# A change to a kernel

A Trainium2 kernel in Tile. Each change is traced through the code before it is run; then its result is given, and at the end why.

## The inputs

From the reference program:

~~~python
D_MODEL = 1024
BATCH = 1
SEQ = 128
DEPTH = 2
DEC_BATCH = 1
DEC_SEQ = 512
PAST_LEN = 128
GRID_W = 64
D_MIX = D_MODEL
MIX_W = D_MIX // 4
CHUNK = 128
EPS = 1e-6
SSD_HEAD_DIM = 64
SSD_HEADS = MIX_W // SSD_HEAD_DIM
SSD_GROUPS = 2
SSD_STATE = 64
SSD_CONV = 4
SSD_XBC = MIX_W + 2 * SSD_GROUPS * SSD_STATE
SSD_COLS = MIX_W + SSD_XBC + 2 * SSD_HEADS
RET_HEADS = 4
RET_HEAD_DIM = MIX_W // RET_HEADS
ROPE_BASE = 10000.0
RET_COLS = 4 * MIX_W
S5_GROUP_CH = 16
S5_GROUPS = MIX_W // S5_GROUP_CH
S5_STATE = 64
S5_COLS = MIX_W
LRU_BLOCKS = 4
LRU_BLOCK = MIX_W // LRU_BLOCKS
LRU_CONV = 4
LRU_C = 8.0
LRU_COLS = 2 * MIX_W
IN_COLS = SSD_COLS + RET_COLS + S5_COLS + LRU_COLS
D_FF = ((8 * D_MODEL // 3 + 127) // 128) * 128
FFN_CONV = 3
kernel_name = 'hybrid_diffusion_parallel_ssm_step'
_first_inputs = setup_inputs
_narrow_inputs = setup_inputs
~~~

The reference program's inputs, by name, type and shape:

~~~text
x_prompt: float32 [1, 128, 1024]
x_sample: float32 [1, 512, 1024]
state_ssd: float32 [1, 2, 2, 4, 64, 64]
state_ret: float32 [1, 2, 2, 4, 64, 64]
state_s5: float32 [1, 2, 2, 16, 64, 2]
state_lru: float32 [1, 2, 2, 256]
c: float32 [1, 1024]
c_ctx: float32 [1024]
norm1_w: float32 [2, 1024]
norm2_w: float32 [2, 1024]
mod_w: float32 [2, 1024, 6144]
mod_b: float32 [2, 6144]
w_in: float32 [2, 1024, 2568]
ssd_conv_w: float32 [2, 4, 512]
ssd_conv_b: float32 [2, 512]
ssd_dt_bias: float32 [2, 2, 4]
ssd_a_log: float32 [2, 2, 4]
ssd_d: float32 [2, 4]
ssd_norm_w: float32 [2, 256]
ret_gn_w: float32 [2, 256]
s5_lam_re: float32 [2, 2, 16, 64]
s5_lam_im: float32 [2, 2, 16, 64]
s5_log_step: float32 [2, 2, 16]
s5_b_re: float32 [2, 16, 64, 16]
s5_b_im: float32 [2, 16, 64, 16]
s5_c_re: float32 [2, 16, 16, 64]
s5_c_im: float32 [2, 16, 16, 64]
s5_d: float32 [2, 256]
s5_glu_w: float32 [2, 256, 512]
lru_conv_w: float32 [2, 4, 256]
lru_conv_b: float32 [2, 256]
lru_wa: float32 [2, 2, 4, 64, 64]
lru_ba: float32 [2, 2, 4, 64]
lru_wx: float32 [2, 2, 4, 64, 64]
lru_bx: float32 [2, 2, 4, 64]
lru_lambda: float32 [2, 2, 256]
w_out: float32 [2, 1024, 1024]
ffn_w_up: float32 [2, 1024, 5632]
ffn_conv_w: float32 [2, 3, 2816]
ffn_conv_b: float32 [2, 2816]
ffn_w_down: float32 [2, 2816, 1024]
final_norm_w: float32 [1024]
~~~

## The kernel

This version passes the check below. Parts that the changes do not touch are left out, as marked.

~~~python
from contextlib import ExitStack
import numpy as np
import concourse.bass as bass
import concourse.tile as tile
from concourse import mybir
from concourse._compat import with_exitstack
F32 = mybir.dt.float32
F32R = mybir.dt.float32r
I32 = mybir.dt.int32
AF = mybir.ActivationFunctionType
ALU = mybir.AluOpType
PSUM = bass.MemoryType.PSUM
DRAM = bass.MemoryType.DRAM
P = 128
NT = 640
PGW = 648
PGB = 656
P0, S0 = 2, 133
EPS = 1e-6
L = 2
HALF = ((0, 320), (320, 320))
HO = (1, 0)
SEG = (((0, 128, P0), (128, 192, S0)), ((0, 320, S0 + 192),))
CSEG = (((0, 128, 1), (128, 192, 0)), ((0, 320, 0),))
GRP = (6, 6, 6, 4)
NF = 22
TB = 81
SK = 2
PB = "b"
EXTRA = ''
TBA = 1
PCP = 1
TSC = 1
TSZ = 1
TSR = 1
LB = 1
FPS = 2
MR = 'C'
ORDER = ("s5 gb lru lru gb ssd ssd z lru ssd z ret ret ssd ret ssd ret ret ret ret",
         "s5 ssd gb lru ssd lru gb z lru ssd z ret ssd ret ret ssd ret ret ret ret")
RAWS = 5
SPLITS = 5
_PAR = [
    ("norm1", 8), ("norm2", 8), ("mod_b", 48), ("scw", 16), ("scb", 4), ("dtb", 8), ("alog", 8),
    ("sd", 2), ("snw", 2), ("gnw", 2), ("lre", 16), ("lim", 16), ("lst", 16), ("s5i", 32),
    ("lcw", 8), ("lcb", 2), ("lba", 4), ("lbx", 4), ("lam", 4), ("lri", 4), ("fcw", 66), ("fcb", 22),
]
PAR = {}
_o = 0
for _n, _w in _PAR:
    PAR[_n] = (_o, _w)
    _o += _w
NPAR = _o
_CST = [
    ("idn", 128), ("ones", 128), ("triU", 128), ("triL", 128), ("cen", 128), ("j64", 128),
    ("rdec", 512), ("rrow", 512), ("rtail", 8), ("rcd", 4),
]
CST = {}
_o = 0
for _n, _w in _CST:
    CST[_n] = (_o, _w)
    _o += _w
NCST = _o
@with_exitstack
def hybrid_kernel(ctx: ExitStack, tc: tile.TileContext, I, O, dbg=None):
    nc = tc.nc
    fresh, last = {}, {}
    hold = [None, None]
    sec = ["start"]
    class Eng:
        def __init__(self, e):
            self.e = e
        def __getattr__(self, name):
            f = getattr(self.e, name)
            def call(*a, **k):
                r = f(*a, **k)
                if dbg is not None and hasattr(r, "ins"):
                    dbg[r.ins.name] = sec[0]
                out = a[0] if a else k.get("out", k.get("out_ap"))
                tag = fresh.pop(out.tensor.name, None)
                ins = r.ins
                order = mybir.DependencyInfo(mybir.DependencyClass.NoSync, mybir.DependencyReason.SCHED_ONLY)
                if tag is not None:
                    if tag in last:
                        tc.add_manual_dep(ins, last[tag], order, reason="tiles in order")
                    last[tag] = ins.name
                if hold[0] is not None:
                    tc.add_manual_dep(ins, hold[0], order, reason="after")
# ... lines 89 to 91 left out
    V, G, A, T, SP = Eng(nc.vector), Eng(nc.gpsimd), Eng(nc.scalar), Eng(nc.tensor), Eng(nc.sync)
    def pool(name, bufs=1, **kw):
        return ctx.enter_context(tc.tile_pool(name=name, bufs=bufs, **kw))
# ... lines 95 to 100 left out
    PAGES = {"A": 12, "B": 12, "C": 12, "Ya": 2, "Yb": 2, "Yc": 2, "Yd": 2, "H": 16}
    if EXTRA:
        PAGES[EXTRA] += 1
    BANKS = {"mm": 3, "a": 1, "b": 2, "c": 1, "mod": 1}
    def page(tag, dt=F32, name="pg"):
        t = pgp.tile([P, PGB if tag == "B" else PGW], dt, tag=tag, name=name, bufs=PAGES[tag])
        fresh[t.tensor.name] = tag
        return t
    def paged(tag, shape, name, dt=F32):
        n = int(np.prod(shape))
        t = page(tag, dt, name)[:, :n]
        if len(shape) == 1:
            return t
        names = "abcd"[:len(shape)]
        return t.rearrange(f"p ({' '.join(names)}) -> p {' '.join(names)}", **dict(zip(names[1:], shape[1:])))
    def bank(tag):
        t = psp.tile([P, 512], F32, tag=tag, name=tag, bufs=BANKS[tag])
        fresh[t.tensor.name] = tag
        return t
    def r2f(ap):
        return ap.bitcast(F32)
    ct = cst.tile([P, NCST], F32, name="ct")
    ret0 = CST["rdec"][0]
    def load_consts(part):
        w = slice(0, ret0) if part == 0 else slice(ret0, NCST)
        SP.dma_start(ct[:, w], I["cst"][:, w])
    def C(name):
        o, w = CST[name]
        return ct[:, o:o + w]
    glob = cst.tile([P, 24], F32, name="glob")
    SP.dma_start(glob, I["glob"])
    par = [cst.tile([P, NPAR], F32, name=f"par{l}") for l in range(L)]
    SP.dma_start(par[0], I["par"][0])
    c_eps = cst.tile([P, 1], F32, name="c_eps")
    V.memset(c_eps, EPS)
    c_tiny = cst.tile([P, 1], F32, name="c_tiny")
    V.memset(c_tiny, 1e-30)
    idn = C("idn")
    def pr(l, name, i=0, n=None):
        o, w = PAR[name]
        return par[l][:, o + i:o + (w if n is None else i + n)]
    x = [None] * 8
    xd = [drm.tile([8, P, NT], F32, name=f"xd{l}") for l in range(L)]
    def load_x(l):
        for k in range(8):
            x[k] = page("B", name="x")[:, :NT]
            SP.dma_start(x[k], I["x"][k] if l == 0 else xd[l][k])
    lo_eng = [G, V]
    lo_i = [0]
    def wsplit(ap, n, cut=512, le=None, tag=None):
        out = []
        for c0 in range(0, n, cut):
            w = min(cut, n - c0)
            raw = wp.tile([P, 512], F32, tag="raw", name="raw", bufs=RAWS)
            SP.dma_start(raw[:, :w], ap[:, c0:c0 + w])
            if tag:
                hi, lo = page(tag, F32R, "whi")[:, :512], page(tag, F32R, "wlo")[:, :512]
            else:
                hi = wp.tile([P, 512], F32R, tag="hi", name="hi", bufs=SPLITS)
                lo = wp.tile([P, 512], F32R, tag="lo", name="lo", bufs=SPLITS)
            A.copy(hi[:, :w], raw[:, :w])
            lo_i[0] += 1
            (le or lo_eng[lo_i[0] % len(lo_eng)]).tensor_tensor(lo[:, :w], raw[:, :w], r2f(hi[:, :w]), op=ALU.subtract)
            out.append((c0, c0 + w, hi, lo))
        return out
    def split(src, hi, lo, eng=None):
        A.copy(hi, src)
        (eng or G).tensor_tensor(lo, src, r2f(hi), op=ALU.subtract)
    def mm3(ps, wh, wl, mh, ml, first, last):
        T.matmul(ps, wh, mh, start=first, stop=False)
        T.matmul(ps, wh, ml, start=False, stop=False)
        T.matmul(ps, wl, mh, start=False, stop=last)
    def col_tile(w, act, nk=8, width=128, halves=(0, 1), col=None, ks=None, out=None):
        col = col or (lambda k: k * width)
        some = ks or range(nk)
        old = sec[0]
        sec[0] = old + "*"
        out = [out] if out is not None else [bank("mm") for _ in halves]
        for c0, c1, hi, lo in w:
            ks = [k for k in some if c0 <= col(k) < c1]
            for ps, h in zip(out, halves):
                o, n = HALF[h]
                for k in ks:
                    c = slice(col(k) - c0, col(k) - c0 + width)
                    mm3(ps[:width, :n], hi[:, c], lo[:, c], act[k][0][:, o:o + n], act[k][1][:, o:o + n],
                        k == 0, k == nk - 1)
        sec[0] = old
        return out
    def first_tiles(units, act, steps=None):
        ws = [wsplit(u, 1024, le=G) for u in units]
        out = [[None, None] for _ in ws]
        for ks in steps or ():
            for h in HO:
                for i, (w, o) in enumerate(zip(ws, out)):
                    if o[h] is None:
                        o[h] = bank("a" if i and h == HO[1] else "mm")
                    col_tile(w, act, halves=(h,), ks=ks, out=o[h])
        if steps:
# ... lines 199 to 203 left out
    s4 = cst.tile([P, 8, 32], F32, name="s4")
    G.memset(s4, 0.0)
    A.activation(s4[:, :, 0:2], glob[:, 8:24].rearrange("p (k c) -> p k c", c=2), AF.Silu)
    mod0 = cst.tile([P, 2, 8, 2], F32, name="mod0")
    modT = [[mod0[:, c] if l == 0 and c < 2 else cst.tile([P, 8, 2], F32, name=f"mod{l}_{c}") for c in range(6)]
            for l in range(L)]
    def mod_turn(ps):
        rows = smp.tile([P, 512], F32, tag="modtt", name="modtt")[:, 0:256]
        A.copy(rows, ps[:, 0:256])
        for i in range(2):
            T.transpose(ps[:, 256 + 128 * i:384 + 128 * i], rows[:, 128 * i:128 * i + 128], idn)
        return ps[:, 256:512]
    def mod_first(q):
        ps = bank("mod")
# ... lines 218 to 226 left out
        src = mod_turn(ps).rearrange("p (k j r) -> p j k r", k=2, j=4)[:, :, :, 0:2]
        ks = slice(2 * q, 2 * q + 2)
        V.tensor_tensor(mod0[:, :, ks], src[:, 0:2],
                        pr(0, "mod_b", 0, 16).rearrange("p (c k) -> p c k", c=2)[:, :, ks].unsqueeze(3).to_broadcast(
# ... lines 231 to 233 left out
    def mod_units(l, c, pages):
        ps = bank("mod")
        after = mybir.DependencyInfo(mybir.DependencyClass.Sync, mybir.DependencyReason.DATA)
        n = 2 if pages == "B" else 1
        for k0 in range(0, 8, n):
            raws = [page(pages, name="mraw")[:, :512] for _ in range(2 * n)]
            dmas = [SP.dma_start(raws[i], I["mod_w"][l, c, k0 + i // 2, :, 512 * (i % 2):512 * (i % 2) + 512])
                    for i in range(2 * n)]
            for j in range(4 * n):
                k, b = k0 + j // 4, j % 4
                mm = T.matmul(ps[32 * b:32 * b + 32, 0:256], s4[:, k, :], raws[j // 2][:, 256 * (j % 2):256 * (j % 2) + 256],
                              start=k == 0, stop=k == 7, tile_position=(0, 32 * b))
                if j // 2 < 2 * n - 1:
                    tc.add_manual_dep(mm.ins, dmas[-1].ins.name, after, reason="all at a time")
            if k < 7:
                yield
        src = mod_turn(ps).rearrange("p (i j r) -> p j i r", i=2, j=4)[:, :, :, 0:2]
        V.tensor_tensor(modT[l][c].rearrange("p (j i) r -> p j i r", i=2), src,
                        pr(l, "mod_b", c * 8, 8).rearrange("p (j i) -> p j i", i=2).unsqueeze(3).to_broadcast([P, 4, 2, 2]),
                        op=ALU.add)
        yield
    fill = []
    def mod_queue(l, chunks, pages):
        for c in chunks:
            fill.append(mod_units(l, c, pages))
    fcount = [0]
    def filler(n=1, skip=False):
        if skip:
            fcount[0] += 1
            if fcount[0] % SK:
                return
        old = sec[0]
        sec[0] = "mod"
        while n and fill:
            try:
                next(fill[0])
                n -= 1
            except StopIteration:
                fill.pop(0)
        sec[0] = old
    def drain():
        while fill:
            filler()
    amul = [[cst.tile([P, 8, 2], F32, name=f"am{l}_{i}") for i in range(2)] for l in range(L)]
    def mod_scale(l, i, ks=slice(0, 8)):
        nw = pr(l, "norm1" if i == 0 else "norm2")[:, ks]
        am = amul[l][i][:, ks]
        V.scalar_tensor_tensor(am, modT[l][1 + 3 * i][:, ks], 1.0,
                               nw.unsqueeze(2).to_broadcast([P, ks.stop - ks.start, 2]), op0=ALU.add, op1=ALU.mult)
        V.tensor_scalar(am, am, -0.5, None, op0=ALU.mult)
    def rsqrt_of(ms, q, p, out):
        A.activation(q, ms, AF.Abs_reciprocal_sqrt, bias=c_eps)
        V.scalar_tensor_tensor(p, ms, EPS, q, op0=ALU.add, op1=ALU.mult)
        V.tensor_tensor(p, p, q, op=ALU.mult)
        V.scalar_tensor_tensor(out, p, -3.0, q, op0=ALU.add, op1=ALU.mult)
    class Norm:
        def __init__(self):
            self.acc = page("Ya", name="nacc")
            self.rs = page("Ya", name="nrs")
        def add(self, k, h, tag="mod", tail=False):
            o, n = HALF[h]
            acc = self.acc[:, o:o + n]
# ... lines 296 to 300 left out
            if k < 7 or h == HO[0]:
                (G if k in (1, 3, 5) and not tail else V).tensor_tensor(acc, acc, sq, op=ALU.add)
            if k < 7:
                return
            ps = bank(tag)[:, :n]
            T.matmul(ps, C("ones"), acc, start=True, stop=h == HO[0])
            if h == HO[1]:
                T.matmul(ps, C("ones"), sq, start=False, stop=True)
            rsqrt_of(ps, acc, sq, self.rs[:, o:o + n])
        def first(self):
            pss = [bank("b")[:, :HALF[h][1]] for h in HO]
            for k in range(8):
                for ps, h in zip(pss, HO):
                    o, n = HALF[h]
                    sq = page("Yb", name="nsq")[:, :n]
                    A.activation(sq, x[k][:, o:o + n], AF.Square, scale=1.0 / 32.0)
                    T.matmul(ps, C("ones"), sq, start=k == 0, stop=k == 7)
            for ps, h in zip(pss, HO):
                o, n = HALF[h]
                rsqrt_of(ps, self.acc[:, o:o + n], page("Yb", name="nsq")[:, :n], self.rs[:, o:o + n])
        def apply(self, l, i, h, hh, ks=range(8)):
            am, sh = amul[l][i], modT[l][3 * i]
            o, n = HALF[h]
            for k in ks:
                t = page("Yc" if k % 4 < 2 else "Yd", name="nt")
                hi, lo = [v[:, o:o + n] for v in hh[k]]
                for a, w, c in CSEG[h]:
                    w = slice(a, a + w)
                    V.scalar_tensor_tensor(t[:, w], x[k][:, o:o + n][:, w], am[:, k, c:c + 1], self.rs[:, o:o + n][:, w],
                                           op0=ALU.mult, op1=ALU.mult)
                for a, w, c in CSEG[h]:
                    w = slice(a, a + w)
                    A.activation(hi[:, w], t[:, w], AF.Identity, bias=sh[:, k, c:c + 1])
                for a, w, c in CSEG[h]:
                    w = slice(a, a + w)
                    if k % 2:
                        A.activation(t[:, w], t[:, w], AF.Identity, bias=sh[:, k, c:c + 1])
                    else:
                        V.scalar_tensor_tensor(lo[:, w], t[:, w], sh[:, k, c:c + 1], r2f(hi[:, w]),
                                               op0=ALU.add, op1=ALU.subtract)
                if k % 2:
                    G.tensor_tensor(lo, t[:, :n], r2f(hi), op=ALU.subtract)
    def h_pages():
        return [(page("H", F32R, "hhi"), page("H", F32R, "hlo")) for _ in range(8)]
    def residual(m, h, ps, gate):
        o, n = HALF[h]
        for a, w, c in CSEG[h]:
            xs = x[m][:, o + a:o + a + w]
            V.scalar_tensor_tensor(xs, ps[:, a:a + w], gate[:, m, c:c + 1], xs, op0=ALU.mult, op1=ALU.add)
    def zero_pads(pg):
        G.memset(pg[:, 0:2], 0.0)
        G.memset(pg[:, 130:133], 0.0)
        G.memset(pg[:, 645:648], 0.0)
    EVP = 400
    def evac(pss, pg, rows=P):
        with tc.high_priority(EVP):
            for h in range(2):
                o, n = HALF[h]
                A.copy(pg[:rows, o:o + n], pss[h][:rows, :n])
    def evac_padded(pss, pg):
        zero_pads(pg)
        with tc.high_priority(EVP):
            for h in range(2):
                for a, w, d in SEG[h]:
                    A.copy(pg[:, d:d + w], pss[h][:, a:a + w])
    def conv(src, dst, w, b, left, ntap, act=True):
        n = 643
        for i in range(ntap):
            s = src[:, 2 + i - left:2 + i - left + n]
            d = dst[:, 2:2 + n]
            if i == 0 and act:
                A.activation(d, s, AF.Identity, scale=w[:, i:i + 1], bias=b)
            elif i == 0:
                V.tensor_scalar(d, s, w[:, i:i + 1], b, op0=ALU.mult, op1=ALU.add)
            else:
                V.scalar_tensor_tensor(d, s, w[:, i:i + 1], d, op0=ALU.mult, op1=ALU.add)
    cnt = {}
    def sm(shape, dt=F32):
        n = int(np.prod(shape))
        w, k = (16, 22) if n <= 16 else (32, 10) if n == 32 else (40, 12)
        cnt[w] = cnt.get(w, 0) + 1
        t = smp.tile([P, n], dt, tag=f"s{w}_{cnt[w] % k}", name="s")
        return t if len(shape) == 1 else t.rearrange("p (a b) -> p a b", b=shape[1])
    def s_tt(a, b, op, out=None):
        out = sm(a.shape[1:]) if out is None else out
        V.tensor_tensor(out, a, b, op=op)
        return out
    def s_ts(a, s0, op0, s1=None, op1=None, out=None, dt=F32):
        out = sm(a.shape[1:], dt) if out is None else out
        if op1 is None:
            V.tensor_scalar(out, a, s0, None, op0=op0)
        else:
            V.tensor_scalar(out, a, s0, s1, op0=op0, op1=op1)
        return out
    def s_stt(a, s, b, op0, op1, out=None):
        out = sm(a.shape[1:]) if out is None else out
        V.scalar_tensor_tensor(out, a, s, b, op0=op0, op1=op1)
        return out
    M_, A_, S_ = ALU.mult, ALU.add, ALU.subtract
    MAGIC = 12582912.0
    def s_exp(xin, out=None):
        xc = s_ts(xin, 88.0, ALU.min, -87.0, ALU.max)
        k = s_ts(xc, 1.4426950408889634, M_, MAGIC, A_)
        s_ts(k, MAGIC, S_, out=k)
        r = s_stt(k, -0.693359375, xc, M_, A_, out=xc)
        s_stt(k, 2.12194440e-4, r, M_, A_, out=r)
        p = s_ts(r, 1.0 / 5040.0, M_)
        for c in (1.0 / 720, 1.0 / 120, 1.0 / 24, 1.0 / 6, 0.5, 1.0):
            p = s_stt(p, c, r, A_, M_, out=p)
        p = s_ts(p, 1.0, A_, out=p)
        e = s_ts(k, 127.0, A_, 8388608.0, M_, dt=I32)
        return s_tt(p, e.bitcast(F32), M_, out=out)
    def s_log1p(t, out=None):
        d = s_ts(t, 2.0, A_)
        V.reciprocal(d, d)
        s = s_tt(t, d, M_, out=d)
        s2 = s_tt(s, s, M_)
        p = s_ts(s2, 1.0 / 17, M_)
        for c in (1.0 / 15, 1.0 / 13, 1.0 / 11, 1.0 / 9, 1.0 / 7, 1.0 / 5, 1.0 / 3):
            p = s_stt(p, c, s2, A_, M_, out=p)
        p = s_stt(p, 1.0, s, A_, M_, out=p)
        return s_ts(p, 2.0, M_, out=out)
    def s_softplus(xin, sign=1.0, out=None):
        y = s_ts(xin, sign, M_)
        na = s_stt(y, -1.0, y, M_, ALU.min)
        e = s_exp(na, out=na)
        lg = s_log1p(e)
        return s_stt(y, 0.0, lg, ALU.max, A_, out=out)
    def s_cis(th, out):
# ... lines 430 to 449 left out
        g1 = s_ts(m, 0.5, ALU.is_ge)
# ... lines 451 to 453 left out
        s_tt(g1, g3, S_, out=sg[:, 0])
# ... lines 455 to 459 left out
        return s_tt(cs, sg, M_, out=out)
    def p_cmul(a, b, out, conj=False):
        t, u = sm([2, 16]), sm([2, 16])
        s_tt(a[:, 0:1].to_broadcast([P, 2, 16]), b, M_, out=t)
        s_tt(a[:, 1:2].to_broadcast([P, 2, 16]), b[:, ::-1], M_, out=u)
        s_tt(t[:, 0], u[:, 0], A_ if conj else S_, out=out[:, 0])
        if conj:
            s_tt(u[:, 1], t[:, 1], S_, out=out[:, 1])
        else:
            s_tt(t[:, 1], u[:, 1], A_, out=out[:, 1])
        return out
    def p_sq(a, out):
        t = s_tt(a, a, M_)
        s_stt(a[:, 0], 2.0, a[:, 1], M_, M_, out=out[:, 1])
        s_tt(t[:, 0], t[:, 1], S_, out=out[:, 0])
        return out
    s5d = []
    for l in range(L):
        s5d.append((drm.tile([8, P, 512], F32, name=f"wb{l}"), drm.tile([8, P, 512], F32, name=f"wc{l}"),
                    drm.tile([8, P, PGB], F32, name=f"tb{l}"), drm.tile([16, 16, 15, 16], F32, name=f"zz{l}")))
    s5x0 = [cst.tile([P, 16, 2, 2], F32, name=f"s5x0_{l}") for l in range(L)]
    s5ph = [cst.tile([P, 2, 16], F32, name=f"s5ph_{l}") for l in range(L)]
    DH = (slice(0, 64), slice(64, 128))
    def s5_prep(l):
        wb, wc, tb, zz = s5d[l]
        p1, p2, p3, pc = ("C", "C", "C", "C") if l else ("A", "B", "B", "Yc")
        def keep(name, shape):
            return smp.tile([P] + shape, F32, tag=f"k_{name}", name=name)
        def cmul(a, b, out, tmp, conj=False):
            for i in range(2):
                V.tensor_tensor(out[i], a[i], b[0], op=M_)
                V.tensor_tensor(tmp[i], a[1 - i], b[1], op=M_)
                V.tensor_tensor(out[i], out[i], tmp[i], op=S_ if (i == 1) == conj else A_)
# ... lines 493 to 608 left out
            def wide(t):
                return t[:, o:o + 4].unsqueeze(2).to_broadcast([P, 4, 8, 16])
            def pwr(t):
                return t[:, o:o + 4, :].unsqueeze(3).to_broadcast([P, 4, 8, 16])
            def big(tag):
                return paged(p3, [4, 8, 16], tag)
# ... lines 615 to 657 left out
    def s5_mixer(l, hh, y, steps):
        u = []
        yield
        tiles = first_tiles([I["w_in"][l, 4 + i] for i in range(2)], hh, steps)
# ... lines 662 to 686 left out
        fin = smp.tile([P, 2, 16], F32, tag="s5fin", name="s5fin")
        yt = []
        W = 4 * TB
        def block(t, g):
            z = zz[:, g]
            SP.dma_start(t, bass.AP(tensor=z.tensor, offset=z.offset, ap=[[16, 8], [3840, 16], [1, 128]]))
# ... lines 693 to 701 left out
            def gi(t):
                return t.rearrange("p (g i c) -> p g i c", g=2, i=2)
# ... lines 704 to 771 left out
        st = smp.tile([P, 2, 16], F32, tag="s5st", name="s5st")
# ... lines 773 to 793 left out
    def lru_mixer(l, hh, y):
# ... lines 795 to 797 left out
        kk = smp.tile([P, 4], F32, tag="lkk", name="lkk")
        s_softplus(pr(l, "lam"), -1.0, out=kk)
        V.tensor_scalar(kk, kk, 2.0, None, op0=M_)
        k2 = smp.tile([P, 4], F32, tag="lk2", name="lk2")
        V.tensor_scalar(k2, kk, -2.0, None, op0=M_)
        hb = smp.tile([P, 8], F32, tag="lhb", name="lhb")
        V.tensor_scalar(hb[:, 0:4], pr(l, "lba"), 0.5, None, op0=M_)
        V.tensor_scalar(hb[:, 4:8], pr(l, "lbx"), 0.5, None, op0=M_)
        st = smp.tile([P, 2, 2], F32, tag="lst", name="lst")
        n = 644
        hs = []
        for i in range(2):
            yield
            pss = col_tile(wsplit(I["w_in"][l, i], 1024), hh)
            raw = page("A", name="lraw")
            evac_padded(pss, raw)
# ... lines 814 to 817 left out
            for d in range(2):
                o = 2 * d + i
                gt = []
                for ax in range(2):
                    t = page("A", name="lg")
                    for h in range(2):
                        ps = bank("mod" if l and h else "a")
                        T.matmul(ps[:, 0:322], gw[d][:, ax, i, :], xr[:, 2 + 322 * h:324 + 322 * h], start=True, stop=True)
                        A.activation(t[:, 2 + 322 * h:324 + 322 * h], ps[:, 0:322], AF.Tanh, scale=0.5,
                                     bias=hb[:, 4 * ax + o:4 * ax + o + 1])
                    gt.append(t)
                th = page("A", name="lT")[:, 2:2 + n]
                tr = gt[0][:, 2:2 + n]
                A.activation(th, tr, AF.Tanh, scale=kk[:, o:o + 1], bias=kk[:, o:o + 1])
                A.activation(tr, tr, AF.Exp, scale=k2[:, o:o + 1], bias=k2[:, o:o + 1])
                ds.append((th, tr, gt[1]))
            if LB:
                hold[0] = hold[1]
# ... lines 836 to 859 left out
        SP.dma_start(O["st_lru"][l], st)
        yield
        for i in range(2):
            for a, w, s in ((0, 128, P0), (128, 512, S0)):
                G.tensor_tensor(y[i][:, a:a + w], y[i][:, a:a + w], hs[i][:, s:s + w], op=M_)
    def gates(l, hh, units, out, func):
        for i in range(2):
            yield
            pss = col_tile(wsplit(I["w_in"][l, units[i]], 1024), hh)
            for h in range(2):
                o, w = HALF[h]
                if func is None:
                    A.activation(out[i][:, o:o + w], pss[h][:, :w], AF.Tanh, scale=0.5)
                    V.scalar_tensor_tensor(out[i][:, o:o + w], out[i][:, o:o + w], 1.0, pss[h][:, :w], op0=A_, op1=M_)
                else:
                    A.activation(out[i][:, o:o + w], pss[h][:, :w], func)
        yield
    def chunk_cols(k):
        return P0 if k == 0 else S0 + 128 * (k - 1)
    def tokens(src, cols, tag, put):
        for k0, n in ((0, 1), (1, 4)):
            ps = bank(tag)
            for k in range(n):
                c = cols(k0 + k)
                T.transpose(ps[:, 128 * k:128 * k + 128], src[:, c:c + 128], idn)
            put(ps[:, 0:128 * n].rearrange("p (k c) -> p k c", c=128), k0, n)
    def enter_states(tag, btag, src, t, lhs, rhs, cd, out):
        S = [paged(tag, [4, 128], "S") for _ in range(2)]
# ... lines 888 to 890 left out
        for d in range(2):
            ps = bank(btag)
            for j in range(4):
                k = 0 if j == 0 else j if d == 0 else 5 - j
                T.matmul(ps[:, 128 * j:128 * j + 128], lhs[:, k], rhs[d][:, k], start=True, stop=True)
            blk = [slice(64 * g, 64 * g + 64) for g in range(2)]
            for j in range(3):
                ck = j if d == 0 else 3 - j
# ... lines 899 to 902 left out
            for b in blk:
                A.copy(out[b, d], ps[b, b])
        return S
    cumd = [drm.tile([40, P], F32, name=f"cumd{l}") for l in range(L)]
    def ssd_mixer(l, hh, y):
        dr = smp.tile([P, 8, 8], F32, tag="dtraw", name="dtraw")
        SP.dma_start(dr, I["w_dt"][l].rearrange("p (k c) -> p k c", c=8))
        dw = smp.tile([P, 8, 16], F32R, tag="dtw", name="dtw")
        V.tensor_copy(dw[:, :, 0:8], dr)
        V.tensor_tensor(dw[:, :, 8:16], dr, r2f(dw[:, :, 0:8]), op=S_)
        yield
        if TSC:
            V.tensor_scalar(pr(l, "scw", 0, 20), pr(l, "scw", 0, 20), 0.5, None, op0=M_)
        dtc = page("C", name="dtc")
        old = sec[0]
        sec[0] = old + "*"
        for o, n in HALF:
            ps = bank("mm")
            for k in range(8):
                for j in range(2):
                    T.matmul(ps[:16, :n], dw[:, k], hh[k][j][:, o:o + n], start=k + j == 0, stop=k + j == 8)
            A.copy(dtc[0:16, o:o + n], ps[:16, :n])
        sec[0] = old
        ps = bank("c")
        for t in range(5):
# ... lines 928 to 932 left out
        dt = smp.tile([P, 40], F32, tag="dt", name="dt")
# ... lines 934 to 936 left out
        la = smp.tile([P, 5, 8], F32, tag="la", name="la")
        V.tensor_tensor(la, dt3, na.unsqueeze(1).to_broadcast([P, 5, 8]), op=M_)
        V.tensor_scalar(la, la, -1.0, None, op0=M_)
        ps = bank("c")
# ... lines 941 to 943 left out
        cum = smp.tile([P, 5, 8], F32, tag="cum", name="cum")
# ... lines 945 to 947 left out
        ncum = smp.tile([P, 5, 4], F32, tag="ncum", name="ncum")
# ... lines 949 to 952 left out
        ps = bank("c")
        T.transpose(ps[0:40, 0:128], cr_.rearrange("p a b -> p (a b)"), idn)
        A.copy(dtc[0:40, 0:128], ps[0:40, 0:128])
        SP.dma_start(cumd[l], dtc[0:40, 0:128])
        V.tensor_tensor(tl, pv[:, 2], cum, op=S_)
# ... lines 958 to 960 left out
        cd = smp.tile([P, 5, 2, 2], F32, tag="scd", name="scd")
# ... lines 962 to 964 left out
        tw = smp.tile([P, 2, 2, 5, 2], F32, tag="tw", name="tw")
# ... lines 966 to 968 left out
        def conv_tile(u, i):
            pss = col_tile(wsplit(I["w_in"][l, u], 1024), hh)
            rw = page("C", name="sraw")
            evac_padded(pss, rw)
            xc = page("C", name="sxc")
            conv(rw, xc, pr(l, "scw", 4 * i, 4), pr(l, "scb", i, 1), 2, 4)
            if TSC:
                A.activation(rw[:, 2:645], xc[:, 2:645], AF.Tanh)
                V.scalar_tensor_tensor(xc[:, 2:645], rw[:, 2:645], 1.0, xc[:, 2:645], op0=A_, op1=M_)
            else:
                A.activation(xc[:, 2:645], xc[:, 2:645], AF.Silu)
            return xc
        yield
        bt = conv_tile(6, 2)
        yield
        cr = conv_tile(7, 3)
        gp = [paged("C", [5, 128], "sG") for _ in range(2)]
        for g in range(2):
            rows = slice(64 * g, 64 * g + 64)
            for k0, n in ((0, 4), (4, 1)):
                ps = bank("c")
                for k in range(n):
                    c0 = chunk_cols(k0 + k)
                    T.matmul(ps[:, 128 * k:128 * k + 128], bt[rows, c0:c0 + 128], cr[rows, c0:c0 + 128], start=True,
                             stop=True)
                A.copy(gp[g][:, k0:k0 + n], ps[:, 0:128 * n].rearrange("p (k c) -> p k c", c=128))
        btok = paged("C", [5, 128], "btok")
        tokens(bt, chunk_cols, "c", lambda ps, k0, n: A.copy(btok[:, k0:k0 + n], ps))
        so = smp.tile([P, 2, 2, 64], F32, tag="sso", name="sso")
        for t in range(2):
            yield
            xt = conv_tile(8 + 2 * t, t)
            xk = paged("C", [5, 128], "xk")
            tokens(xt, chunk_cols, "c", lambda ps, k0, n: A.copy(xk[:, k0:k0 + n], ps))
            xs = [paged("C", [5, 128], "sxs") for _ in range(2)]
            for d in range(2):
                G.tensor_tensor(xs[d].rearrange("p k (g c) -> p k g c", g=2), xk.rearrange("p k (g c) -> p k g c", g=2),
                                tw[:, d, t].unsqueeze(3).to_broadcast([P, 5, 2, 64]), op=M_)
            S = enter_states("C", "c", I["st_ssd"][l], t, btok, xs, lambda d, k: cd[:, k, d, t:t + 1], so[:, :, t])
            gtag = "a" if t else "c"
            for k in range(5):
                c0 = chunk_cols(k)
                cb = page("C", name="scb")
                r = 8 * k + 4 * t
# ... lines 1013 to 1015 left out
                for g in range(2):
                    h = 2 * g + t
                    hs = slice(128 * g, 128 * g + 128)
                    A.activation(e[:, hs], cb[:, hs], AF.Identity, bias=ncum[:, k, h:h + 1])
                    V.scalar_tensor_tensor(e[:, hs], cb[:, 256 + 128 * g:384 + 128 * g], cum[:, k, 4 + h:5 + h], e[:, hs],
                                           op0=S_, op1=ALU.min)
                    A.activation(dm[:, hs], C("triL"), AF.Copy, scale=dt3[:, k, 4 + h:5 + h])
                    V.scalar_tensor_tensor(dm[:, hs], C("triU"), dt3[:, k, h:h + 1], dm[:, hs], op0=M_, op1=A_)
                A.activation(e, e, AF.Exp)
                if k:
                    ce = cb[:, 0:512].rearrange("p (d c) -> p d c", d=2)[:, :, 0:128]
                    for g in range(2):
                        rows = slice(64 * g, 64 * g + 64)
                        A.activation(ce[rows], cb[rows, 0:512].rearrange("p (d g c) -> p d g c", d=2, g=2)[:, :, g, :], AF.Exp)
                    V.tensor_tensor(ce, ce, cr[:, c0:c0 + 128].unsqueeze(1).to_broadcast([P, 2, 128]), op=M_)
                G.tensor_tensor(e, e, dm, op=M_)
                for g in range(2):
                    hs = slice(128 * g, 128 * g + 128)
                    V.tensor_tensor(dm[:, hs], e[:, hs], gp[g][:, k], op=M_)
                out = bank(gtag)[:, 0:128]
                for g in range(2):
                    w = slice(64 * g, 64 * g + 64)
                    T.matmul(out[w], xk[:, k, w], dm[:, 128 * g:128 * g + 128], start=True, stop=k == 0,
                             tile_position=(0, 64 * g))
                if k:
                    for d in range(2):
                        T.matmul(out, S[d][:, k - 1], ce[:, d], start=False, stop=d == 1)
                V.scalar_tensor_tensor(xt[:, c0:c0 + 128], xt[:, c0:c0 + 128], pr(l, "sd", t, 1), out, op0=M_, op1=A_)
            for a, w, s in ((0, 128, P0), (128, 512, S0)):
                V.tensor_tensor(y[t][:, a:a + w], y[t][:, a:a + w], xt[:, s:s + w], op=M_)
        SP.dma_start(O["st_ssd"][l], so)
        nw = smp.tile([P, 2], F32, tag="snw", name="snw")
# ... lines 1048 to 1062 left out
    def ret_mixer(l, hh, y):
# ... lines 1064 to 1067 left out
        so = smp.tile([P, 2, 2, 64], F32, tag="rso", name="rso")
        cosp, sinp = page("A", name="rcos"), page("A", name="rsin")
        SP.dma_start(cosp[:, :512], I["rot"][0])
        SP.dma_start(sinp[:, :512], I["rot"][1])
        def rotated(u):
            pss = col_tile(wsplit(I["w_in"][l, u], 1024), hh)
            q = page("A", name="rq")
            evac(pss, q)
            sw = page("A", name="rsw")
            V.stream_shuffle(sw[:, :512], q[:, 128:640], swap)
            V.tensor_tensor(sw[:, :512], sw[:, :512], sinp[:, :512], op=M_)
            G.tensor_tensor(q[:, 128:640], q[:, 128:640], cosp[:, :512], op=M_)
            V.tensor_tensor(q[:, 128:640], q[:, 128:640], sw[:, :512], op=A_)
            return q
        def attend(t, q, kx):
            ktok = paged("A", [5, 128], "ktok")
            tokens(kx, lambda k: 128 * k, "b", lambda ps, k0, n: A.copy(ktok[:, k0:k0 + n], ps))
            vs = [paged("A", [5, 128], "rvs") for _ in range(2)]
            for d in range(2):
                for g in range(2):
                    w = slice(64 * g, 64 * g + 64)
                    A.activation(vs[d][:, :, w], vk[t][:, :, w], AF.Copy, scale=rtail[:, d, 2 * t + g:2 * t + g + 1])
            S = enter_states("A", "b", I["st_ret"][l], t, ktok, vs, lambda d, k: rcd[:, d, t:t + 1], so[:, :, t])
            qe = [paged("A", [4, 128], "qe") for _ in range(2)]
            for d in range(2):
                G.tensor_tensor(qe[d], q[:, 128:640].rearrange("p (k c) -> p k c", c=128),
                                rrow[:, d, t, :].unsqueeze(1).to_broadcast([P, 4, 128]), op=M_)
            m = [paged("A", [5, 128], "rM") for _ in range(2)]
            for k0, n in ((0, 4), (4, 1)):
                pss = [bank("b") for _ in range(2)]
                for k in range(n):
                    cs = slice(128 * (k0 + k), 128 * (k0 + k) + 128)
                    for g in range(2):
                        rows = slice(64 * g, 64 * g + 64)
                        T.matmul(pss[g][:, 128 * k:128 * k + 128], kx[rows, cs], q[rows, cs], start=True, stop=True)
                for g in range(2):
                    V.tensor_tensor(m[g][:, k0:k0 + n], pss[g][:, 0:128 * n].rearrange("p (k c) -> p k c", c=128),
                                    C("rdec")[:, 256 * t + 128 * g:256 * t + 128 * g + 128].unsqueeze(1).to_broadcast(
                                        [P, n, 128]), op=M_)
            for k0, n in ((0, 1), (1, 4)):
                ps = bank("b")
                for k in range(k0, k0 + n):
                    out = ps[:, 128 * (k - k0):128 * (k - k0) + 128]
                    for g in range(2):
                        w = slice(64 * g, 64 * g + 64)
                        T.matmul(out[w], vk[t][:, k, w], m[g][:, k], start=True, stop=k == 0, tile_position=(0, 64 * g))
                    if k:
                        for d in range(2):
                            T.matmul(out, S[d][:, k - 1], qe[d][:, k - 1], start=False, stop=d == 1)
                A.copy(y[t][:, 128 * k0:128 * (k0 + n)], ps[:, 0:128 * n])
        yield
        q = rotated(12)
        yield
        kx = rotated(13)
        yield
        units = wsplit(I["w_in"][l, 14], 1024) + wsplit(I["w_in"][l, 15], 1024)
        vk = [paged("Yc", [5, 128], "rv") for _ in range(2)]
        for c0 in (0, 2, 4):
            n = min(2, 5 - c0)
            ps = bank("mm")
            old = sec[0]
            sec[0] = old + "*"
            for c in range(n):
                for k in range(8):
                    hi, lo = units[k // 2][2:]
                    w = slice((k % 2) * 256, (k % 2) * 256 + 256)
                    mh, ml = [v[:, 128 * (c0 + c):128 * (c0 + c) + 128] for v in hh[k]]
                    o = ps[:, 256 * c:256 * c + 256]
                    T.matmul(o, mh, hi[:, w], start=k == 0, stop=False)
                    T.matmul(o, mh, lo[:, w], start=False, stop=False)
                    T.matmul(o, ml, hi[:, w], start=False, stop=k == 7)
            sec[0] = old
            for i in range(2):
                A.copy(vk[i][:, c0:c0 + n], ps[:, 0:256 * n].rearrange("p (c w) -> p c w", w=256)[:, :, 128 * i:128 * i + 128])
        attend(0, q, kx)
        yield
        q = rotated(16)
        yield
        kx = rotated(17)
        gg = [page("A", name="rg") for _ in range(2)]
        gt = gates(l, hh, (18, 19), gg, None if TSR else AF.Silu)
        next(gt)
        for _ in range(2):
            yield
            next(gt)
        attend(1, q, kx)
        SP.dma_start(O["st_ret"][l], so)
        nw = smp.tile([P, 2], F32, tag="rnw", name="rnw")
        V.tensor_scalar(nw, pr(l, "gnw"), -0.25 if TSR else -0.5, None, op0=M_)
        for t in range(2):
            sq, sp = page("A", name="rsq"), page("A", name="rsp")
            for h in range(2):
                o, n = HALF[h]
                ps = bank("b")
                T.matmul(ps[:, :n], C("cen"), y[t][:, o:o + n], start=True, stop=True)
                A.copy(y[t][:, o:o + n], ps[:, :n])
                A.activation(sq[:, o:o + n], ps[:, :n], AF.Square)
                ps = bank("b")
                T.matmul(ps[:, :n], C("j64"), sq[:, o:o + n], start=True, stop=True)
                rs = sq[:, o:o + n]
                rsqrt_of(ps[:, :n], rs, sp[:, o:o + n], rs)
                V.scalar_tensor_tensor(rs, rs, nw[:, t:t + 1], y[t][:, o:o + n], op0=M_, op1=M_)
                V.tensor_tensor(y[t][:, o:o + n], rs, gg[t][:, o:o + n], op=M_)
    def step(name, g):
        old = sec[0]
        sec[0] = name
        more = next(g, 0) is None
        sec[0] = old
        return more
    def layer(l, norm):
        sec[0] = f"norm{l}"
        hh = h_pages()
        steps = [range(2 * q, 2 * q + 2) for q in range(4)] if l == 0 else None
        for ks in steps or (range(8),):
            if l == 0 and ks[0]:
                mod_first(ks[0] // 2)
            for h in HO:
                norm.apply(l, 0, h, hh, ks)
        normed = hold[1]
        ys = {n: [page(tag, name="y" + n) for _ in range(2)] for n, tag in (("lru", "Ya"), ("ssd", "Yb"))}
        ys["s5"], ys["ret"] = [], []
        gens = {"s5": s5_mixer(l, hh, ys["s5"], steps), "lru": lru_mixer(l, hh, ys["lru"]), "ssd": ssd_mixer(l, hh, ys["ssd"]),
                "ret": ret_mixer(l, hh, ys["ret"]), "gb": gates(l, hh, (2, 3), ys["lru"], AF.Gelu_apprx_tanh),
                "z": gates(l, hh, (9, 11), ys["ssd"], None if TSZ else AF.Silu)}
        for n in gens:
            if n != "ret":
                step(n + str(l), gens[n])
            if l == 0 and n == "s5":
                step("s50", gens[n])
                sec[0] = "prep"
                for i, _ in enumerate(s5_prep(0)):
                    if i == 1:
                        hold[0] = normed
                hold[0] = None
        order = ORDER[l].split()
        for i, n in enumerate(order):
            if n == "ret" and "ret" not in order[:i]:
                if l == 0:
                    drain()
                ys["ret"] += [page("Yd", name="yret") for _ in range(2)]
                step(n + str(l), gens[n])
            step(n + str(l), gens[n])
            if i == 0 and l == 0:
                load_x(0)
            if l == 0 and i >= 1:
                filler(FPS)
        for n in gens:
            assert not step(n + str(l), gens[n])
        drain()
        if l == 0:
            mod_scale(0, 1)
        else:
            load_x(l)
        sec[0] = f"wout{l}"
        def parts(n, tag):
            r = []
            for t in ys[n]:
                h, lo = page(tag, F32R, "yhi"), page(tag, F32R, "ylo")
                split(t[:, :NT], h[:, :NT], lo[:, :NT], V)
                r.append((h, lo))
            return r
        act = parts("lru", "H") + parts("s5", "H")
        for m in range(8):
            pss = col_tile(wsplit(I["w_o1"][l, m], 512), act, nk=4)
            for h in range(2):
                residual(m, h, pss[h], modT[l][2])
        act = parts("ssd", "C") + parts("ret", "A")
        norm = Norm()
        h2 = h_pages()
        us = {}
        pss = {}
        for k0, k1 in ((0, 3), (3, 4)):
            for m in range(3):
                if m not in us:
                    us[m] = wsplit(I["w_o2"][l, m], 512, tag="C")
                pss[m], = col_tile(us[m], act, nk=4, halves=HO[:1], ks=range(k0, k1), out=pss.get(m))
        for h in HO:
            for m in range(8):
                if m not in us:
                    us[m] = wsplit(I["w_o2"][l, m], 512, tag="C" if m < 4 else None)
                ps = pss.pop(m) if m in pss else col_tile(us[m], act, nk=4, halves=(h,))[0]
                residual(m, h, ps, modT[l][2])
                norm.add(m, h)
            norm.apply(l, 1, h, h2)
        f = 0
        if l + 1 < L:
# ... lines 1254 to 1256 left out
        for gi, gn in enumerate(GRP):
            aa = []
            if gi == 1 and l + 1 < L:
                prep = s5_prep(l + 1)
            sec[0] = f"up{l}"
            for k in range(gn):
                if f == 0:
                    gs = first_tiles([I["up"][l, 0], I["up"][l, 2]], h2)
                elif f > 1:
                    gs = [col_tile(wsplit(I["up"][l, 2 * f], 1024), h2)]
                filler(1, True)
                raw = page("Ya", name="fraw")
                evac_padded(gs.pop(0), raw)
                c = page("Yb", name="fc")
                conv(raw, c, pr(l, "fcw", 3 * f, 3), pr(l, "fcb", f, 1), 1, 3, False)
                A.activation(c[:, 2:645], c[:, 2:645], AF.Silu)
                if f == NF - 1:
                    A.activation(c_tiny, c[:, 2:3], AF.Abs_reciprocal_sqrt, scale=0.0, bias=c_eps)
                pu = col_tile(wsplit(I["up"][l, 2 * f + 1], 1024), h2)
                filler(1, True)
                a = page("Yc", name="fa")
                for h in range(2):
                    o, n = HALF[h]
                    for b, w, s in SEG[h]:
                        V.tensor_tensor(a[:, o + b:o + b + w], c[:, s:s + w], pu[h][:, b:b + w], op=M_)
                ah, al = page("A", F32R, "fah"), page("A", F32R, "fal")
                split(a[:, :NT], ah[:, :NT], al[:, :NT], V)
                aa.append((ah, al))
                f += 1
                if gi and l + 1 < L:
                    hold[0] = hold[1]
                    sec[0] = "prep"
                    next(prep, 0)
                    sec[0] = f"up{l}"
                    hold[0] = None
            last = gi == len(GRP) - 1
            sec[0] = f"down{l}"
            ws = {}
            n2 = 8 if last else 2
            for m, hs in [(m, (0, 1)) for m in range(8 - n2)] + [(m, (h,)) for h in HO for m in range(8 - n2, 8)]:
                if m not in ws:
                    ws[m] = wsplit(I["dn"][gi][l, m], gn * 128, 512 if last else 384, tag="C" if last and m < 4 else None)
                pss = col_tile(ws[m], aa, nk=gn, halves=hs)
                for h, ps in zip(hs, pss):
                    residual(m, h, ps, modT[l][5])
                    if last:
                        norm.add(m, h, tail=l + 1 == L and h == HO[1])
                        if l + 1 == L:
                            o, n = HALF[h]
                            A.activation(x[m][:, o:o + n], x[m][:, o:o + n], AF.Copy, scale=fnw[:, m:m + 1])
                filler(1, True)
                if last and l + 1 < L and hs[-1] == (0 if m >= 8 - n2 else 1):
                    SP.dma_start(xd[l + 1][m], x[m])
        sec[0] = "prep"
        if l + 1 < L:
            assert next(prep, 0) == 0
            drain()
            mod_scale(l + 1, 0)
            mod_scale(l + 1, 1)
        return norm
    sec[0] = "init"
    fnw = smp.tile([P, 8], F32, tag="fnw", name="fnw")
    V.tensor_scalar(fnw, glob[:, 0:8], -0.5, None, op0=M_)
# ... lines 1320 to 1327 left out
    for l in range(L):
        norm = layer(l, norm)
    sec[0] = "fin"
    for i, h in enumerate(HO):
        o, n = HALF[h]
# ... lines 1333 to 1336 left out
_PERM = np.concatenate([np.arange(0, 64), np.arange(128, 192), np.arange(64, 128), np.arange(192, 256)])
def constants():
    c = np.zeros((P, NCST), np.float32)
    def put(name, v):
        o, w = CST[name]
        c[:, o:o + w] = np.asarray(v, np.float64).reshape(P, w)
# ... lines 1343 to 1385 left out
def layout(inp):
    n = {k: np.asarray(v) for k, v in inp.items()}
    D = {}
# ... lines 1389 to 1395 left out
    def cols(a):
        return np.swapaxes(a.reshape(a.shape[:-1] + (-1, P)), -1, -2)
    par = np.zeros((L, P, NPAR), np.float32)
    def put(name, v):
        o, w = PAR[name]
        par[:, :, o:o + w] = v.reshape(L, P, w)
# ... lines 1402 to 1413 left out
    def dn(a):
        return a.transpose(0, 1, 3, 2).reshape(L, P, 16)
# ... lines 1416 to 1431 left out
    D["mod_w"] = n["mod_w"].reshape(L, 8, P, 6, 1024).transpose(0, 3, 1, 2, 4)
    w = n["w_in"].reshape(L, 8, P, 2568)
    def unit(c):
        return w[..., c].transpose(0, 2, 1, 3).reshape(L, P, 1024)
    def halfk(c):
        return [w[:, 4 * u:4 * u + 4][..., c].transpose(0, 2, 1, 3).reshape(L, P, 1024) for u in range(2)]
    def tiles(base, perm=np.arange(256)):
        return [unit(base + perm[128 * i:128 * i + 128]) for i in range(len(perm) // 128)]
# ... lines 1440 to 1445 left out
    us += [rq[0], rk[0]] + halfk(r + 512 + np.arange(256)) + [rq[1], rk[1]] + tiles(r + 768)
    D["w_in"] = np.stack(us, axis=1)
    D["w_dt"] = w[..., 768:776].transpose(0, 2, 1, 3).reshape(L, P, 64)
    wo = n["w_out"]
# ... lines 1450 to 1458 left out
    def both(re, im):
        a = np.stack([re, im], axis=1).transpose(0, 3, 1, 2, 4)
        return np.concatenate([a, a], axis=1)
# ... lines 1462 to 1474 left out
    def states(a, head):
        o = np.zeros((L, 2, 64, 2, 2, 2, 64), np.float32)
        for t in range(2):
            for q in range(2):
                o[:, q, :, :, t, q, :] = a[:, :, head(t, q)].transpose(0, 2, 1, 3)
        return o.reshape(L, P, 2, 2, 128)
# ... lines 1481 to 1483 left out
OUTS = {"y": (P, 8, NT), "st_ssd": (L, P, 2, 2, 64), "st_ret": (L, P, 2, 2, 64),
        "st_s5": (L, P, 2, 16), "st_lru": (L, P, 2, 2)}
def unlayout(r):
    y = r["y"].transpose(2, 1, 0).reshape(NT, 1024)
    yp, ys = y[:128][None], y[128:][None]
    def states(a, head):
        a = a.reshape(L, 2, 64, 2, 2, 64)
        o = np.zeros((L, 2, 4, 64, 64), a.dtype)
        for t in range(2):
            for q in range(2):
                o[:, :, head(t, q)] = a[:, q, :, :, t].transpose(0, 2, 1, 3)
        return o[None]
    ssd = states(r["st_ssd"], lambda t, q: 2 * q + t)
    ret = states(r["st_ret"], lambda t, q: 2 * t + q)
    s5 = r["st_s5"].reshape(L, 2, 64, 2, 16).transpose(0, 1, 4, 2, 3)[None]
    lru = r["st_lru"].transpose(0, 2, 3, 1).reshape(L, 2, 256)[None]
    return tuple(np.ascontiguousarray(a) for a in (yp, ys, ssd, ret, s5, lru))
def kernel(**inputs):
    import concourse.bacc as bacc
    from concourse.bass_utils import run_bass_kernel_spmd
    nc = bacc.Bacc("TRN2", target_bir_lowering=False, num_devices=1)
    arrays, I, O = {}, {}, {}
    for name, a in layout(inputs).items():
        arrays[f"in_{name}"] = a
        I[name] = nc.dram_tensor(f"in_{name}", a.shape, mybir.dt.from_np(a.dtype), kind="ExternalInput").ap()
    I["dn"] = [I.pop(f"dn{g}") for g in range(len(GRP))]
    for name, s in OUTS.items():
        O[name] = nc.dram_tensor(f"out_{name}", s, F32, kind="ExternalOutput").ap()
# ... lines 1512 to 1516 left out
~~~

## The check

Each version is built for the chip and then run in the instruction-level simulator with its race detector on. The run must end, and the outputs must be finite and agree with the reference within bounds. A version can fail by a data race, a semaphore race, a deadlock, NaN or inf, wrong values, a read of memory that it has not written, or a refusal by the build. The simulator fills memory that was never written with NaN and refuses most reads of bytes that still belong to an earlier tile. Tile gives a tile its slot at its first write; tiles of one tag take their slots in the order in which the code first writes them, while other ready work may be reordered; a deadlock over slots is found when the kernel is built. The race detector takes semaphore waits and drains, with what follows from them, as order. Queue order serves between TensorE's matmuls and transposes, except in the row-tile case below; on another engine it does not order a compute instruction's write after an earlier compute instruction's read, whatever the distance. It also counts as data races, when nothing orders them, two engines on one PSUM bank and 32-partition quadrant, reads included; two matmuls from different row tiles of one tiling mode into one bank and quadrant; and two Pool instructions in which different Q7 cores both read or both write the same 16 partitions, the cores being counted from each operand's start partition. A wait on an engine's compute instruction covers its earlier compute instructions. Most reads of SBUF or PSUM bytes last written under another tensor's name are refused, padding included.

## Change 1, to the kernel above

~~~diff
--- before.py
+++ after.py
@@ -36,8 +36,10 @@
 LB = 1
 FPS = 2
 MR = 'C'
-ORDER = ("s5 gb lru lru gb ssd ssd z lru ssd z ret ret ssd ret ssd ret ret ret ret",
+ORDER = ("s5 lru gb lru ssd ssd ssd ret ret ret z ssd gb z lru ret ssd ret ret ret ret ret",
          "s5 ssd gb lru ssd lru gb z lru ssd z ret ssd ret ret ssd ret ret ret ret")
+RET = (("q0", "k0", "v", "g0", "g1", "a0", "q1", "k1", "a1"),
+       ("q0", "k0", "v a0", "q1", "k1", "g0", "g1 a1"))
 RAWS = 5
 SPLITS = 5
 _PAR = [
@@ -1115,42 +1117,44 @@
                         for d in range(2):
                             T.matmul(out, S[d][:, k - 1], qe[d][:, k - 1], start=False, stop=d == 1)
                 A.copy(y[t][:, 128 * k0:128 * (k0 + n)], ps[:, 0:128 * n])
-        yield
-        q = rotated(12)
-        yield
-        kx = rotated(13)
-        yield
-        units = wsplit(I["w_in"][l, 14], 1024) + wsplit(I["w_in"][l, 15], 1024)
-        vk = [paged("Yc", [5, 128], "rv") for _ in range(2)]
-        for c0 in (0, 2, 4):
-            n = min(2, 5 - c0)
-            ps = bank("mm")
-            old = sec[0]
-            sec[0] = old + "*"
-            for c in range(n):
-                for k in range(8):
-                    hi, lo = units[k // 2][2:]
-                    w = slice((k % 2) * 256, (k % 2) * 256 + 256)
-                    mh, ml = [v[:, 128 * (c0 + c):128 * (c0 + c) + 128] for v in hh[k]]
-                    o = ps[:, 256 * c:256 * c + 256]
-                    T.matmul(o, mh, hi[:, w], start=k == 0, stop=False)
-                    T.matmul(o, mh, lo[:, w], start=False, stop=False)
-                    T.matmul(o, ml, hi[:, w], start=False, stop=k == 7)
-            sec[0] = old
-            for i in range(2):
-                A.copy(vk[i][:, c0:c0 + n], ps[:, 0:256 * n].rearrange("p (c w) -> p c w", w=256)[:, :, 128 * i:128 * i + 128])
-        attend(0, q, kx)
-        yield
-        q = rotated(16)
-        yield
-        kx = rotated(17)
-        gg = [page("A", name="rg") for _ in range(2)]
-        gt = gates(l, hh, (18, 19), gg, None if TSR else AF.Silu)
-        next(gt)
-        for _ in range(2):
+        vk, qk, gg = [], {}, []
+        def values():
+            units = wsplit(I["w_in"][l, 14], 1024) + wsplit(I["w_in"][l, 15], 1024)
+            vk[:] = [paged("Yc", [5, 128], "rv") for _ in range(2)]
+            for c0 in (0, 2, 4):
+                n = min(2, 5 - c0)
+                ps = bank("mm")
+                old = sec[0]
+                sec[0] = old + "*"
+                for c in range(n):
+                    for k in range(8):
+                        hi, lo = units[k // 2][2:]
+                        w = slice((k % 2) * 256, (k % 2) * 256 + 256)
+                        mh, ml = [v[:, 128 * (c0 + c):128 * (c0 + c) + 128] for v in hh[k]]
+                        o = ps[:, 256 * c:256 * c + 256]
+                        T.matmul(o, mh, hi[:, w], start=k == 0, stop=False)
+                        T.matmul(o, mh, lo[:, w], start=False, stop=False)
+                        T.matmul(o, ml, hi[:, w], start=False, stop=k == 7)
+                sec[0] = old
+                for i in range(2):
+                    A.copy(vk[i][:, c0:c0 + n], ps[:, 0:256 * n].rearrange("p (c w) -> p c w", w=256)[:, :, 128 * i:128 * i + 128])
+        def part(n):
+            if n in "q0 k0 q1 k1":
+                qk[n] = rotated({"q0": 12, "k0": 13, "q1": 16, "k1": 17}[n])
+            elif n == "v":
+                values()
+            elif n in "a0 a1":
+                attend(int(n[1]), qk.pop("q" + n[1]), qk.pop("k" + n[1]))
+            else:
+                if not gg:
+                    gg[:] = [page("A", name="rg") for _ in range(2)]
+                    part.g = gates(l, hh, (18, 19), gg, None if TSR else AF.Silu)
+                    next(part.g)
+                next(part.g)
+        for turn in RET[l]:
             yield
-            next(gt)
-        attend(1, q, kx)
+            for n in turn.split():
+                part(n)
         SP.dma_start(O["st_ret"][l], so)
         nw = smp.tile([P, 2], F32, tag="rnw", name="rnw")
         V.tensor_scalar(nw, pr(l, "gnw"), -0.25 if TSR else -0.5, None, op0=M_)
@@ -1201,10 +1205,11 @@
                 hold[0] = None
         order = ORDER[l].split()
         for i, n in enumerate(order):
-            if n == "ret" and "ret" not in order[:i]:
+            if n == "ret" and "a0" in RET[l][order[:i].count("ret")]:
                 if l == 0:
                     drain()
                 ys["ret"] += [page("Yd", name="yret") for _ in range(2)]
+            if n == "ret" and "ret" not in order[:i]:
                 step(n + str(l), gens[n])
             step(n + str(l), gens[n])
             if i == 0 and l == 0:
~~~

### Trace

1. The hunks.
 - Hunk 1 alters `ORDER[0]` (turn order in layer 0) and adds `RET`, one string per turn of the retention mixer. `ORDER[1]` is kept.
 - Hunk 2 rewrites the tail of `ret_mixer`. `values()` and `part()` replace straight code. It touches page tag A (12 slots), Yc (2), banks "mm" and "b", and the containers `vk`, `qk`, `gg`.
 - Hunk 3 moves `drain()` and the two Yd pages from the first "ret" to the turn whose string holds "a0". The priming `step` stays at the first "ret".

2. Do the turn counts still match, given `assert not step(...)`?
 - Layer 0 "ret" stands at indices 7, 8, 9, 15, 17, 18, 19, 20, 21, so 9 turns; `RET[0]` has 9 strings.
 - The priming step stops at the first `yield` of `for turn in RET[l]`. Step 1 runs "q0", step 9 runs "a1" and then the tail to the end.
 - Layer 1 has "ret" at 11, 13, 14, 16, 17, 18, 19, so 7, against 7 strings.
 - The other counts in layer 0 are s5 1, lru 3, gb 2, z 2, ssd 5, the same as in the old string. The asserts hold.

3. Does `part` dispatch rightly?
 - `n in "q0 k0 q1 k1"` is a substring test. "v", "a0", "a1", "g0" and "g1" are not in it.
 - "g0" is not in "a0 a1", so it reaches the else branch.
 - There `gg[:]` is filled once, `next(part.g)` primes, and `next(part.g)` runs unit 18. "g1" skips the `if not gg` block and runs unit 19.
 - `attend` reads `vk` by closure, and `vk[:] =` mutates that same list before "a0" in both tuples.
 - `qk.pop("q0")` and `qk.pop("k0")` follow their stores; the same holds for 1. Units 12, 13, 16, 17 are the old ones.

4. Does `RET[l][order[:i].count("ret")]` stay in range and hit on time?
 - The last index is 8 in layer 0 and 6 in layer 1.
 - Layer 0: "a0" is entry 5, the sixth "ret", at order index 18. Layer 1: entry 2 is "v a0", at index 14.
 - `ys["ret"] +=` extends the list already passed to `ret_mixer`, so `y[t]` exists when `A.copy(y[t][...` runs. The priming step does not index `y`.

5. Are values that cross generators still produced before they are read?
 - lru's third turn (index 14) does `G.tensor_tensor(y[i]..., y[i]..., hs[i]...)`. gb writes `y[0]` at index 2 and `y[1]` at 12.
 - The fourth ssd turn (index 11) multiplies `y[0]`, which z writes at 10. The fifth (16) multiplies `y[1]`, which z writes at 13.
 - The final retention loop reads `gg[t]`, written in "g0" and "g1", and `y[t]`, written in "a0" and "a1".
 - The writes precede the reads in code order; Tile then makes the waits from access history.

6. Tag A has 12 slots. Does the early retention start exceed them while lru is unfinished?
 - lru leaves `hs`, two tiles read at index 14. Their tag is in unprinted lines; A is the pessimistic assumption.
 - At indices 7 to 9: hs 2, `cosp`, `sinp`, q0, and `rsw`, gives 6; with k0 in place of the dead `rsw` plus a new `rsw`, 7. "v" takes no A page.
 - At index 14 the hs pages end. "g0" at 15 writes `gg[0]`, "g1" at 17 writes `gg[1]`. Live: cos, sin, q0, k0, gg0, gg1, so 6.

7. Does "a0" at index 18 fit on top of these 6? Before, the base at `attend(0)` was 4.
 - `ktok` brings it to 7, two `vs` to 9, two `S` to 11.
 - The matmuls of `enter_states` read `ktok` and `vs`; neither is read afterwards, so three slots come back, leaving 8.
 - Two `qe` give 10, two `m` give 12. `kx` and `q` are still read when `m` is made, so the peak is exactly 12 of 12.
 - `qe` may get its first write only when slots are free. The holders of those slots are waiting on earlier code alone (`S` and its matmuls), so no cycle arises from the printed lines.
 - Part of `enter_states` is left out. One more transient page there would make 12 at the `S` stage, still within the limit.

8. Could a long-lived page of `s5` also sit in tag A? `yt` and the filling of `ys["s5"]` are in lines left out. If those two pages were in A, the old peak would have been 12 and the new one 14, a slot deadlock. The printed lines do not show such a page, so this stays an open risk and not a finding.

9. Later trips on tag A.
 - After "a0", q0, k0, S, qe and m are released.
 - "q1" at 19: cos, sin, gg 2, q1, `rsw` gives 6. "k1" at 20 gives 7.
 - "a1" at 21: cos and sin have had their last read in "k1", so the base is q1, k1, gg 2, and the peak is 4 + 6 = 10. The closing `rsq`, `rsp` fall below that.
 - Layer 1 keeps the old sequence: "k1" no longer calls `page` for `gg`, but slots go by first write, which was always in the gates turn.

10. Does the later `drain()` starve the filler?
 - The filler now runs during "q0", "k0" and "v". Its page tag in layer 0 is in lines left out.
 - "v" at index 9, before the drain, takes both Yc pages and holds `vk[0]` to "a0" and `vk[1]` to "a1". A filler on Yc would meet those held slots. The yret pair on Yd is still created only after `drain()`, so a filler on Yd is safe; on B or C the raw tiles end within each filler step.
 - By the end of index 8 there have been 8 × 2 = 16 filler steps; nothing printed puts the raws in Yc.

11. Banks. Retention uses "mm" and "b", whose tiles end inside a turn: `rotated` takes 2 of 3 "mm", and `attend` takes `pss` 2 of 2 "b". The filler's "mod" bank spans turns, but in layer 0 lru picks "a" through `"mod" if l and h else "a"`. ssd's t = 1 takes "a" at index 16, after lru's gate matmuls. Tags are separate banks, so a moved turn adds no shared bank between engines.

12. Operands and constants. `values()` keeps the same matmul flags: `start=k == 0` per 256-column group, and each group of one bank finishes before the next starts. On flag semantics the Trainium skill's PSUM page says a new first matmul clears the bits and not the data, so the finished first group keeps its sums. rdec and rrow come from `ct` tile views, tracked by Tile. The point where the second constants part is loaded is left out; the printed `layer` lines touched by this change contain no such load.

13. Weighing. Counts, dispatch, cross-mixer order and banks close on printed lines. The riskiest new access is the first write of `m` in "a0" with `gg` already live: 12 of 12 A pages, closed by the last reads of `ktok` and `vs` in `S = enter_states("A", "b", ...)`. The residual risk is a slot deadlock from an unprinted long-lived page in A or Yc. The forecast is that the version passes.

Verdict before the run: it passes the check (chance of passing: 77 in 100).

### Result

The version passed the check.

## Why change 1 passed

A near version read memory that it had not written, or went out of bounds:

~~~text
RuntimeError: Attempt to read data for sbuf tensor yssd_477 (id: 131) accessed memory that's potentially conflicting with
  - nsq_187 (line 108, id: 59)
~~~

From that version to this one:

~~~diff
--- before.py
+++ after.py
@@ -37,5 +37,5 @@
 FPS = 2
 MR = 'C'
-ORDER = ("s5 lru gb lru ssd ssd ssd ret ret ret ssd z gb z lru ret ssd ret ret ret ret ret",
+ORDER = ("s5 lru gb lru ssd ssd ssd ret ret ret z ssd gb z lru ret ssd ret ret ret ret ret",
          "s5 ssd gb lru ssd lru gb z lru ssd z ret ssd ret ret ssd ret ret ret ret")
 RET = (("q0", "k0", "v", "g0", "g1", "a0", "q1", "k1", "a1"),
~~~

The reorder can break at the hand-over from "z" to "ssd". `ssd_mixer` multiplies in place, `V.tensor_tensor(y[t]..., y[t]..., xt..., op=M_)`, so `y[t]` must already hold the gate that the z generator writes. The z generator writes one half per turn.

After the priming step, "ssd" turn 4 runs t = 0 and turn 5 runs t = 1. In the passing `ORDER[0]`, "z" stands at index 10 and "ssd" turn 4 at 11. The second "z" is at 13 and "ssd" turn 5 at 16. Code order is what Tile's tracking of accesses builds on, so the string is what keeps this right.

The near version swaps only those two words: "ret ret ret ssd z gb z". Its fourth "ssd" turn (index 10) then comes before the first "z" (11). The product becomes the first access to its `yssd` page. That page has tag Yb, whose slot was earlier used by `nsq`, also a Yb page. The message names just that: `yssd_477` read while the bytes conflict with `nsq_187`. It does not name the half; `y[0]` is likely, since `y[1]` keeps its order. The deciding rule, refusal of a read of an earlier tile's bytes, comes from the check, and the message shows it.

On a chip. No chip run of this version is shown, and a pass in the simulator leaves that open.

The trace in hindsight. The forecast was right. Step 5 decided it: "The fourth ssd turn (index 11) multiplies `y[0]`, which z writes at 10", the very pair that the near version swaps. The recounts agree: 9 and 7 retention turns, 12 pages of tag A at the peak of "a0", 10 at "a1", 16 filler steps at most by the end of index 8.

Step 13 named the first write of `m` as the riskiest access, while the near run failed at the one step 5 closed. Steps 6, 7, 8, 10 and 12 rest partly on left-out lines: the tag of `hs`, `enter_states`, the s5 pages, the filler's tag, the constants load. The pass settles the slot doubts of steps 7, 8 and 10 as no deadlock in this build.

To carry over. When a change reorders turns of generators that share a page, count each generator's yields, including the priming step, and check that the turn that first writes each half comes before the turn that multiplies it in place.
